# A change to a kernel

A Trainium2 kernel in raw Bass for eight cores. Each change is traced through the code before it is run; then its result is given, and at the end why.

## The inputs

From the reference program:

~~~python
D_MODEL = 1024
BATCH = 1
SEQ = 512
DEPTH = 1
CHUNK = 64
Q_BLOCK = 128
HEAD_DIM = 64
N_HEADS_FOX = D_MODEL // (2 * HEAD_DIM)
N_HEADS_DIFF = D_MODEL // (2 * HEAD_DIM)
FOX_WIDTH = N_HEADS_FOX * HEAD_DIM
DIFF_WIDTH = N_HEADS_DIFF * HEAD_DIM
MIX_WIDTH = FOX_WIDTH + DIFF_WIDTH
DIFF_HALF = HEAD_DIM // 2
IN_PROJ_WIDTH = 3 * FOX_WIDTH + N_HEADS_FOX + 3 * DIFF_WIDTH
REL_BUCKETS = 32
REL_MAX_DIST = 128
PLE_DIM = 256
PEER_HEADS = 8
PEER_N_KEYS = 128
PEER_N_EXPERTS = PEER_N_KEYS * PEER_N_KEYS
PEER_KEY_DIM = 256
PEER_TOPK = 16
PEER_TOKEN_BLOCK = 128
EPS = 1e-6
NEG_INF = -1e30
kernel_name = "fox_diffattn_peer_hybrid_layer"
_drawn_inputs = setup_inputs
def setup_inputs(seed: int = 0) -> dict:
    key = jax.random.key(seed)
    ks = jax.random.split(key, 32)
    nrm = lambda k, shape, scale: jax.random.normal(k, shape, jnp.float32) * scale
    gain = lambda k, shape: 1.0 + 0.1 * jax.random.normal(k, shape, jnp.float32)
    return {
        "x": nrm(ks[0], (BATCH, SEQ, D_MODEL), 1.0),
        "p": nrm(ks[1], (DEPTH, BATCH, SEQ, PLE_DIM), 1.0),
        "mix_norm": gain(ks[2], (DEPTH, D_MODEL)),
        "w_in": nrm(ks[3], (DEPTH, D_MODEL, IN_PROJ_WIDTH), D_MODEL ** -0.5),
        "b_f": 3.0 + 0.5 * jax.random.normal(ks[4], (DEPTH, N_HEADS_FOX), jnp.float32),
        "fox_q_gain": gain(ks[5], (DEPTH, HEAD_DIM)),
        "fox_k_gain": gain(ks[6], (DEPTH, HEAD_DIM)),
        "diff_q_gain": gain(ks[7], (DEPTH, DIFF_HALF)),
        "diff_k_gain": gain(ks[8], (DEPTH, DIFF_HALF)),
        "lambda_q1": nrm(ks[9], (DEPTH, DIFF_HALF), 0.1),
        "lambda_k1": nrm(ks[10], (DEPTH, DIFF_HALF), 0.1),
        "lambda_q2": nrm(ks[11], (DEPTH, DIFF_HALF), 0.1),
        "lambda_k2": nrm(ks[12], (DEPTH, DIFF_HALF), 0.1),
        "diff_sub_gain": gain(ks[13], (DEPTH, HEAD_DIM)),
        "rel_bias_table": nrm(ks[14], (REL_BUCKETS, N_HEADS_DIFF), 0.5),
        "w_out": nrm(ks[15], (DEPTH, MIX_WIDTH, D_MODEL), MIX_WIDTH ** -0.5),
        "peer_norm": gain(ks[16], (DEPTH, D_MODEL)),
        "peer_w_query": nrm(ks[17], (DEPTH, D_MODEL, PEER_HEADS * PEER_KEY_DIM), D_MODEL ** -0.5),
        "peer_sub_keys": nrm(ks[18], (DEPTH, PEER_HEADS, 2, PEER_N_KEYS, PEER_KEY_DIM // 2),
                             (PEER_KEY_DIM // 2) ** -0.5),
        "peer_expert_in": nrm(ks[19], (DEPTH, PEER_N_EXPERTS, D_MODEL), D_MODEL ** -0.5),
        "peer_expert_out": nrm(ks[20], (DEPTH, PEER_N_EXPERTS, D_MODEL), 0.5),
        "ple_norm": gain(ks[21], (DEPTH, D_MODEL)),
        "ple_w_gate": nrm(ks[22], (DEPTH, D_MODEL, D_MODEL), D_MODEL ** -0.5),
        "ple_w_proj": nrm(ks[23], (DEPTH, PLE_DIM, D_MODEL), PLE_DIM ** -0.5),
    }
def setup_inputs(seed=0):
    import zlib
    import numpy as np
    out = dict(_drawn_inputs(seed))
    spreads = {}
    factors = {'lambda_q2': 3.573, 'ple_norm': 3.442}
    for name, (base, spread) in spreads.items():
        noise = np.random.default_rng([zlib.crc32(name.encode()), seed]).standard_normal(out[name].shape)
        drawn = base * np.exp(spread * noise) if base else spread * noise
        out[name] = __import__('jax').numpy.asarray(drawn.astype(out[name].dtype))
    for name, factor in factors.items():
        out[name] = (out[name] * factor).astype(out[name].dtype)
    return out
~~~

## The kernel

This version passes the check below. Parts that the changes do not touch are left out, as marked.

~~~python
from contextlib import ExitStack
import numpy as np
import concourse.bass as bass
from concourse import mybir
ALU = mybir.AluOpType
ACT = mybir.ActivationFunctionType
AX_X = mybir.AxisListType.X
F32 = mybir.dt.float32
F32R = mybir.dt.float32r
U32 = mybir.dt.uint32
CORES = 8
P = 128
SEQ = 512
D = 1024
OWN = SEQ // CORES
# ... lines 16 to 21 left out
TILES = SEQ // P
CHUNKS = D // P
HEAD = 64
HALF = HEAD // 2
HEADS = 8
PAIRS = HEADS // 2
# ... lines 28 to 39 left out
STEPS = HEADS // 2
# ... lines 41 to 47 left out
EPS = 1e-6
# ... lines 49 to 52 left out
K_UNIT = TILES
VD_UNIT = TILES + 2 * PAIRS
# ... lines 55 to 59 left out
LOW_AT = 32
# ... lines 61 to 64 left out
def layer(nc, x_t, x, x_own_t, x_own, consts, own_masks, rows8, cols, peer_rows, lambdas, b_f, bucket_hot, rel_table,
          w_blocks, w_forget, w_q, w_out, w_query, sub_keys, experts, w_gate, w_proj, p_t, out,
          rel_flat):
    with ExitStack() as whole:
        def sem(name):
            return whole.enter_context(nc.semaphore(name))
        at = [(nc.sbuf_base + 31) // 32 * 32]
        def sb(name, shape, dtype=F32):
            size = int(np.prod(shape[1:])) * 4
            t = nc.alloc_sbuf_tensor_at(name, shape, dtype, offset=at[0])
            at[0] += (size + 31) // 32 * 32
            assert at[0] <= nc.sbuf_usable_end, (name, at[0] - nc.sbuf_usable_end)
            return t
        def sb_at(name, shape, offset, end, dtype=F32):
            size = int(np.prod(shape[1:])) * 4
            assert offset + size <= end, (name, offset + size - end)
            return nc.alloc_sbuf_tensor_at(name, shape, dtype, offset=offset)
        banks = whole.enter_context(nc.psum_tensor("banks", [P, 8, 512], F32))
# ... lines 83 to 101 left out
        early_at = at[0]
        w_query0 = sb("w_query0", [P, CHUNKS, 2, 2 * KEY_DIM])
        early_end = at[0]
        fz = sb_at("fz", [HEADS, 6, SEQ], early_at, early_end)
        k_parts = sb_at("k_parts", [P, 2, SEQ], early_at, early_end, F32R)
        q_high = sb_at("q_high", [P, 2, PAIRS, P], early_at + 2 * SEQ * 4, early_end, F32R)
        q_low = sb_at("q_low", [P, PAIRS, P], early_at + 4 * SEQ * 4, early_end, F32R)
        d_mask = sb_at("d_mask", [P, SEQ], early_at + 6 * SEQ * 4, early_end)
        sk_at = at[0]
        sk = sb("sk", [P, ROUNDS, QUARTERS, 2, KEYS])
# ... lines 112 to 117 stand in the diff
        own_forward = sb_at("own_forward", [P, HEADS], sk_at + 2 * SEQ * 4 + P * 8, at[0])
        late_at = at[0]
        nT_hi = sb("nT_hi", [P, CHUNKS, SEQ], F32R)
        nT_lo = sb("nT_lo", [P, CHUNKS, SEQ], F32R)
# ... lines 122 to 125 left out
        near_bias = sb("near_bias", [P, NEAR, HEADS])
# ... lines 127 to 129 left out
        w_f_parts = sb_at("w_f_parts", [P, CHUNKS, P], w_p_at, at[0], F32R)
        gate_at = at[0]
        f_mask = sb("f_mask", [P, SEQ])
        q_hot = sb("q_hot", [P, 2 * PAIRS, P])
        kT = sb("kT", [P, 2, SEQ])
        k_sq_at = at[0]
        k_sq = sb("k_sq", [P, SEQ])
        k_lo = sb_at("k_lo", [P, SEQ], k_sq_at, at[0], F32R)
        k_hi = sb("k_hi", [P, SEQ], F32R)
# ... lines 139 to 144 stand in the diff
        p_sb = sb("p_sb", [P, P_RING, SEQ])
        lam_tmp = sb_at("lam_tmp", [P, 64], p_at, at[0])
        lam_row = sb_at("lam_row", [P, 4 * HALF], p_at + 256, at[0])
        w_f = sb_at("w_f", [P, CHUNKS, HEADS], p_at + 1024, at[0])
        bf = sb_at("bf", [HEADS, 1], p_at + 2048, at[0])
        hot = sb_at("hot", [BUCKETS, REL_COLS], p_at + 2080, at[0])
        table = sb_at("table", [BUCKETS, HEADS], p_at + 2080 + REL_COLS * 4, at[0])
        mean_diag = sb_at("mean_diag", [P, TILES, P], p_at + 3 * SEQ * 4, at[0])
        pT_at = at[0]
        pT = sb("pT", [P, PAIRS, TILES, P])
        q_sq = sb_at("q_sq", [P, 512], pT_at + 2048, at[0])
        q_tok = sb_at("q_tok", [P, 512], pT_at + 4096, at[0])
        n_own = sb_at("n_own", [P, CHUNKS, OWN], pT_at + 6144, at[0])
        q_ms = sb_at("q_ms", [P, 4, 16], pT_at, at[0])
        diag = sb("diag", [P, 2, OWN])
        oT = sb("oT", [P, 2 * PAIRS, OWN])
        o_sq = sb_at("o_sq", [P, PAIRS, OWN], pT_at, at[0])
        wide_at = at[0]
        x_raw = sb("x_raw", [P, CHUNKS, X_AT + SEQ])
        x_sb = sb("x_sb", [P, TILES, D])
        wq_sb = sb_at("wq_sb", [P, CHUNKS, D], wide_at, at[0])
        w_o = sb_at("w_o", [P, CHUNKS, D], wide_at, at[0])
        end = at[0]
        at[0] = late_at
        w_query_late = sb("w_query_late", [P, STEPS - 2, CHUNKS, 2, 2 * KEY_DIM])
        turned_ring = sb_at("turned_ring", [P, 2 * (STEPS - 2), 2 * D], late_at, at[0])
        w_g_late = sb("w_g_late", [P, CHUNKS - EARLY_GATES, D])
# ... lines 172 to 179 left out
        w_query1 = sb("w_query1", [P, CHUNKS, 2, 2 * KEY_DIM])
        query_ring = sb_at("query_ring", [P, 2, 2 * D], at[0] - QUERY_BYTES, at[0])
        w_query_of = [w_query0, w_query1] + [w_query_late[:, k] for k in range(STEPS - 2)]
        w_g_first = sb_at("w_g_first", [P, D], bias_at, w_p_at)
# ... lines 184 to 219 left out
        small_in, x_in = sem("small_in"), [sem(f"x_in{i}") for i in range(TILES)]
# ... lines 221 to 223 left out
        wquery_in = [sem(f"wquery_in{k}") for k in range(STEPS)]
# ... lines 225 to 227 left out
        filled, eps_ready = sem("filled"), sem("eps_ready")
        ones_ready = sem("ones_ready")
        x_sq, x_mean, x_ln, x_ri, own_ri = sem("x_sq"), sem("x_mean"), sem("x_ln"), sem("x_ri"), sem("own_ri")
# ... lines 231 to 237 stand in the diff
        f_done, f_step, c_ready, c_moved = sem("f_done"), sem("f_step"), sem("c_ready"), sem("c_moved")
        f_low = sem("f_low")
# ... lines 240 to 244 left out
        k_squared, k_mean, k_ln, k_inv, k_ready = (sem("k_squared"), sem("k_mean"), sem("k_ln"), sem("k_inv"),
                                                   sem("k_ready"))
        q_parts, k_high_rows, k_low_rows = sem("q_parts"), sem("k_high_rows"), sem("k_low_rows")
        k_low, hot_ready = sem("k_low"), sem("hot_ready")
        s_done, s_far, s_max, s_neg, s_shift = sem("s_done"), sem("s_far"), sem("s_max"), sem("s_neg"), sem("s_shift")
        p_ready, t_inv, diag_ready = sem("p_ready"), sem("t_inv"), sem("diag_ready")
        pT_done, pT_ready, o_done, o_out = sem("pT_done"), sem("pT_ready"), sem("o_done"), sem("o_out")
# ... lines 252 to 268 left out
        QYT_BANK, Y_BANKS, GATE_BANKS, PLE_BANK = 6, (7, 4), (0, 1), 6
        S_BANKS, PT_BANK, PROJ_BANK, MEAN_BANK, O_BANK = (0, 1), 2, 4, 6, 7
# ... lines 271 to 278 stand in the diff
        TURNED_ORDER = (0, 2, 4, 6, 1, 3, 5, 7)
        PICKS_FROM = (0, 1, 8) + tuple(range(TOPK, PICKS, TOPK))
# ... lines 281 to 285 left out
        def tiles_of(n):
            return 1 if n < PAIRS else 2
# ... lines 288 to 292 left out
        def slot_free(engine, b):
            if b < K_BLOCK - 1:
                engine.wait_ge(vf_part, b + 1)
            else:
                engine.wait_ge(proj_done, TILES if b < K_BLOCK else K_UNIT + b - K_BLOCK + 1)
# ... lines 298 to 309 left out
        with nc.Block("layer") as block:
            @block.sync
            def _(sp):
# ... lines 313 to 322 left out
                first_chunks = CHUNKS - RAW_RING * D // (4 * KEY_DIM)
                def load_first_query(first, last):
                    sp.dma_start(w_query0[:, first:last].rearrange("p c s n -> p (c s n)"),
                                 w_query[0][:, first * 4 * KEY_DIM:last * 4 * KEY_DIM]).then_inc(wquery_in[0], 16)
                def load_keys(rnd):
                    half = ROUNDS * QUARTERS * KEYS
                    sp.dma_start(sk[:, rnd].rearrange("p s c n -> p (s c n)"),
                                 sub_keys[:, rnd * half:(rnd + 1) * half]).then_inc(sk_in, 16)
# ... lines 331 to 347 left out
                sp.dma_start(fz[:, 5, :], rows8[:, 0:SEQ]).then_inc(small_in, 16)
                sp.dma_start(bf[:], b_f).then_inc(small_in, 16)
                for i in range(TILES):
                    sp.dma_start(x_sb[:, i, :], x[i * P:(i + 1) * P, :]).then_inc(x_in[i], 16)
                sp.dma_start(n_own[:].rearrange("p c t -> p (c t)"), x_own_t).then_inc(own_in, 16)
                sp.wait_ge(filled, 5)
                for at_row in (0, LOW_AT):
                    sp.dma_start(hot_raw[at_row:at_row + HEADS, :], rows8[:, SEQ:]).then_inc(small_in, 16)
# ... lines 356 to 360 left out
                sp.wait_ge(n_lo, CHUNKS)
# ... lines 362 to 365 left out
                sp.wait_ge(x_sq, TILES)
# ... lines 367 to 372 left out
                for half in range(2):
                    windows = bass.AP(rel_flat.tensor, 0, [[HEADS, OWN], [1, NEAR * HEADS]])
# ... lines 375 to 382 left out
                for b in range(K_BLOCK + 5, BLOCKS):
                    load_block(b)
                    if b < K_BLOCK + 9:
                        load_out_weights(b - K_BLOCK - 5)
                    if b == K_BLOCK + 8:
# ... lines 388 to 408 stand in the diff
                sp.wait_ge(proj_done, UNITS)
                for k in range(2, STEPS):
                    sp.dma_start(w_query_late[:, k - 2].rearrange("p c s n -> p (c s n)"),
                                 w_query[k]).then_inc(wquery_in[k], 16)
# ... lines 413 to 418 left out
            def _(pool):
                nc.gpsimd.memset(w_f_parts[:].bitcast(F32), 0.0).then_inc(filled, 1)
                nc.gpsimd.memset(eps[:], EPS).then_inc(eps_ready, 1)
                nc.gpsimd.memset(ones[:], 1.0).then_inc(ones_ready, 1)
                nc.gpsimd.memset(q_hot[:], 0.0).then_inc(filled, 1)
# ... lines 424 to 431 stand in the diff
                    if b >= SPLIT_RING:
# ... lines 433 to 439 stand in the diff
                                      con[:, MEAN64:MEAN32 + P]).then_inc(hot_ready, 1)
# ... lines 441 to 446 stand in the diff
                    nc.gpsimd.tensor_tensor(k_lo[:], k_sq[:], k_hi[:].bitcast(F32), ALU.subtract).then_inc(k_low, 1)
                    if 1 <= n <= PAIRS:
# ... lines 449 to 457 left out
                for j in range(PICKS):
# ... lines 459 to 462 left out
                    elif j >= FIRST_RING:
# ... lines 464 to 469 left out
                for part, done in enumerate((gathered[(PICKS - 1) % RING], last_out)):
                    nc.gpsimd.indirect_dma_start(out=gathered_rows(PICKS - 1, part * D, (part + 1) * D),
                                                 out_offset=None, in_=experts.rearrange("e (a d) -> (e a) d", a=2),
                                                 in_offset=bass.IndirectOffsetOnAxis(ap=idx_parts[:, part:part + 1],
# ... lines 474 to 479 stand in the diff
                    def product(i, tokens, weight, first, last):
                        return nc.tensor.matmul(banks[:, VF_BANKS[i], :], tokens[:, c, i * P:(i + 1) * P], weight,
# ... lines 482 to 484 left out
                    if c < CHUNKS - 1:
                        for i in range(TILES):
                            product(i, nT_hi, hi, c == 0, False)
                        pe.wait_ge(n_lo, c + 1)
                        for i in range(TILES):
                            product(i, nT_lo, hi, False, False)
                        pe.wait_ge(dve_lo_made, c + 1 if c < 2 else b + 2)
                        for i in range(TILES):
                            t = product(i, nT_hi, lo, False, False)
                        if c % 2:
                            t.then_inc(vf_part, 1)
# ... lines 496 to 498 left out
                    for i in range(TILES):
# ... lines 500 to 502 left out
                def forget_chunk(c):
                    if c == 0:
                        pe.wait_ge(wf_lo, 1)
                    for n in (nT_hi, nT_lo):
                        t = nc.tensor.matmul(banks[:, F_BANK, :], w_f_parts[:, c, :], n[:, c, :],
                                             start=(c == 0 and n is nT_hi), stop=(c == CHUNKS - 1 and n is nT_lo))
                    if c == CHUNKS - 1:
                        t.then_inc(f_done, 1)
                def turn_means():
                    pe.wait_ge(ones_ready, 1)
                    pe.wait_ge(mean_turn, TILES)
                    for i in range(TILES):
                        t = nc.tensor.matmul(banks[:, ROW_BANK, i * P:(i + 1) * P], ones[:], mean_diag[:, i, :],
                                             start=True, stop=True)
                    t.then_inc(mean_rows, 1)
                def wide_chunk(u, c):
                    own = banks[:, PROJ_BANK + u % 2, :]
                    if u < VD_UNIT:
# ... lines 521 to 523 left out
                    if c == 0:
                        if u < K_UNIT + 2:
                            pe.wait_ge(v_out, u - K_UNIT + 1)
                        elif u - 2 < VD_UNIT:
                            pe.wait_ge(k_ready, u - 2 - K_UNIT + 1)
# ... lines 529 to 532 left out
                    first, last = c == 0, c == CHUNKS - 1
                    if u < VD_UNIT:
# ... lines 535 to 537 left out
                    else:
                        i = u % TILES
# ... lines 540 to 545 left out
                def narrow(bank, width, chunks, weight, stationary, n_chunks=CHUNKS, first=0):
                    for c in chunks:
                        for half in range(2):
                            t = nc.tensor.matmul(banks[half * OWN:(half + 1) * OWN, bank, 0:width], stationary(c),
                                                 weight(c, half), start=(c == first), stop=(c == n_chunks - 1))
                    return t
# ... lines 552 to 563 stand in the diff
                    nc.tensor.matmul(banks[:, MEAN_BANK, :], mean, k_lo[:], start=False, stop=True).then_inc(k_mean, 1)
                def pair_scores(n):
                    if n < PAIRS:
# ... lines 567 to 569 left out
                            pe.wait_ge(s_max, n - 1)
                        if n == 0:
                            pe.wait_ge(hot_ready, 2)
# ... lines 573 to 580 stand in the diff
                    m = n - PAIRS
                    for g in range(2):
                        s = slice(g * HEAD, (g + 1) * HEAD)
                        pe.wait_ge(k_low_rows, 2 * m + g + 1)
                        nc.tensor.matmul(banks[:, S_BANKS[g], :], q_high[:, g, m, :], k_parts[:, g, :], start=True,
                                         stop=False)
                        nc.tensor.matmul(banks[:, S_BANKS[g], :], q_low[s, m, :], k_parts[s, g, :], start=False,
                                         stop=True).then_inc(s_done, 1)
                def turn_weights(n):
                    if n >= 2:
                        pe.wait_ge(pT_ready, n - 1)
                    else:
                        pe.wait_ge(v_out, TILES)
                    for g in range(tiles_of(n)):
                        s = score_of(n, g)
                        pe.wait_ge(diag_ready, s + 1)
                        for i in range(TILES):
# ... lines 598 to 605 left out
                def times_values(n, tiles, first, last):
                    m = n % PAIRS
                    at_col = n * OWN
                    for i in tiles:
                        for g in range(2):
                            s = slice(g * OWN, (g + 1) * OWN)
                            t = nc.tensor.matmul(banks[s, O_BANK, at_col:at_col + OWN],
                                                 v_sb[:, i, m * P + g * HEAD:m * P + (g + 1) * HEAD], pT[:, m, i, s],
                                                 start=(first and i == 0), stop=(i == TILES - 1), skip_group_check=True)
                    if last:
                        t.then_inc(o_done, 1)
                def fox_values(n):
                    pe.wait_ge(pT_ready, n + 1)
                    pe.wait_ge(v_out, TILES)
                    if n == 0:
                        pe.wait_ge(q_ready, 6)
                    times_values(n, range(TILES), True, True)
                def diff_values(i):
# ... lines 624 to 630 stand in the diff
                    pe.wait_ge(n_own_ready, 1)
                    pe.wait_ge(own_ri, 1)
# ... lines 633 to 637 left out
                def turn_queries():
# ... lines 639 to 644 left out
                def distances():
                    pe.wait_ge(rel_in, 32)
                    for part in range(REL_COLS // P):
                        t = nc.tensor.matmul(banks[:, REL_BANK, part * HEADS:(part + 1) * HEADS],
                                             hot[:, part * P:(part + 1) * P], table[:], start=True, stop=True)
                    t.then_inc(rel_ps, 1)
                def own_forget():
                    pe.wait_ge(c_ready, 4)
                    nc.tensor.matmul(banks[:, C_BANK, 0:HEADS], own_c[:].rearrange("g a t -> g (a t)"),
                                     con[0:HEADS, IDENT:IDENT + HEADS], start=True, stop=True).then_inc(c_moved, 1)
                    pe.wait_ge(c_moved, 2)
                    nc.tensor.matmul(banks[:, C_BANK, 0:HEADS], con[OWN:P, TURN:TURN + P], own_forward[OWN:P, :],
                                     start=True, stop=True).then_inc(c_moved, 1)
                def own_inverse_rms():
                    pe.wait_ge(con_in, 16)
                    pe.wait_ge(x_ri, 1)
                    nc.tensor.matmul(banks[:, REL_BANK, 0:1], con[OWN:P, TURN:TURN + P], rstd[OWN:P, TILES - 1:TILES],
                                     start=True, stop=True).then_inc(own_ps, 1)
                between = {}
                def after(u, c, step, *args):
                    between.setdefault((u, c), []).append((step, args))
                after(K_UNIT, 1, turn_means)
# ... lines 667 to 684 stand in the diff
                    forget_chunk(c)
                    if c == 1:
                        distances()
                for u in range(K_UNIT, UNITS):
                    for c in range(CHUNKS):
# ... lines 690 to 698 left out
                def project_out(g, chunks):
                    return by_quarters(OUT_BANKS[g], chunks, lambda c, r: w_o[:, c, columns(r)],
                                       lambda c: oT[:, c, g * GROUP:(g + 1) * GROUP], 0, CHUNKS - 1)
# ... lines 702 to 704 left out
                diff_values(TILES - 1)
# ... lines 706 to 730 left out
                                            ident).then_inc(own_turned, 1)
                def own_chunk(g, c):
                    return n2T[:, g, c % 2, quarter(c // 2)]
                def query_step(k):
                    g, rnd = k // ROUNDS, k % ROUNDS
                    pe.wait_ge(wquery_in[2 * rnd], 16 if rnd else 64)
                    pe.wait_ge(wquery_in[2 * rnd + 1], 16 if rnd else 32)
                    if k >= 2:
                        pe.wait_ge(qy_out, k - 1)
                    for j in range(2):
                        pe.wait_ge(own_T, 2 * g + j + 1)
                        t = by_quarters(QY_BANKS[k % 2], range(j, CHUNKS, 2),
                                        lambda c, r: w_query_of[2 * rnd + r // 2][:, c, r % 2, :],
                                        lambda c: own_chunk(g, c), 0, CHUNKS - 1)
# ... lines 745 to 753 left out
                def query_scores(k):
# ... lines 755 to 758 left out
                    elif k == 1:
                        pe.wait_ge(h_ready, 4)
                    for c in range(2):
                        for r in range(QUARTERS):
                            t = nc.tensor.matmul(banks[quarter(r), S_BANKS[k % 2], c * KEYS:(c + 1) * KEYS],
# ... lines 764 to 810 left out
                def gates(g, chunks):
                    pe.wait_ge(wg_in, 48)
                    for c in chunks:
                        pe.wait_ge(own_T, 2 * (GROUPS + g) + c % 2 + 1)
                        t = by_quarters(GATE_BANKS[g], [c], lambda c, r: gate_weights(c)[:, columns(r)],
                                        lambda c: own_chunk(g, c), 0, CHUNKS - 1)
# ... lines 817 to 846 left out
            def _(act):
# ... lines 848 to 861 left out
                for k in range(2):
                    token_high(k)
# ... lines 864 to 870 stand in the diff
                token_high(4)
                high_part(2)
# ... lines 873 to 876 left out
                for i in range(TILES):
# ... lines 878 to 886 left out
                nc.scalar.activation(fz[:, 1, :], banks[0:HEADS, ROW_BANK, :], ACT.Ln).then_inc(row_ri, 1)
# ... lines 888 to 891 left out
                nc.scalar.activation(fz[:, 1, :], fz[:, 0, :], ACT.Abs, bias=bf[:]).then_inc(f_abs, 1)
                act.wait_ge(f_abs, 1)
                nc.scalar.activation(fz[:, 2, :], fz[:, 1, :], ACT.Exp, scale=-1.0).then_inc(f_abs, 1)
                act.wait_ge(f_abs, 2)
                nc.scalar.activation(fz[:, 1, :], fz[:, 2, :], ACT.Ln, bias=1.0).then_inc(f_abs, 1)
# ... lines 897 to 904 left out
                def key_squares(n):
                    act.wait_ge(proj_done, K_UNIT + n + 1)
                    if n:
                        act.wait_ge(k_mean, n)
                    for squares in (k_sq, k_hi):
                        nc.scalar.activation(squares[:], banks[:, PROJ_BANK + n % 2, :], ACT.Square).then_inc(k_squared, 1)
                def key_inverse(n):
                    act.wait_ge(k_mean, n + 1)
                    if n:
                        act.wait_ge(k_ready, n)
                    nc.scalar.activation(k_ri[:], banks[:, MEAN_BANK, :], ACT.Ln).then_inc(k_ln, 1)
                    act.wait_ge(k_ln, n + 1)
                    nc.scalar.activation(k_ri[:], k_ri[:], ACT.Exp, scale=-0.5).then_inc(k_inv, 1)
                def key_high_rows(n):
                    act.wait_ge(k_ready, n + 1)
                    if n > PAIRS:
                        act.wait_ge(s_done, score_of(n))
# ... lines 922 to 924 left out
                def weights(n):
                    for g in range(tiles_of(n)):
                        s = score_of(n, g)
                        act.wait_ge(s_shift, s + 1)
                        nc.scalar.activation(p_sb[:, s % P_RING, :], p_sb[:, s % P_RING, :], ACT.Exp,
                                             bias=shift[:, s:s + 1], accum_out=total[:, s:s + 1]).then_inc(p_ready, 1)
# ... lines 931 to 937 stand in the diff
                    if n < 2 * PAIRS:
# ... lines 939 to 944 stand in the diff
                o_flat = o_sq[:].rearrange("p n t -> p (n t)")
                nc.scalar.activation(o_flat, banks[:, O_BANK, PAIRS * OWN:], ACT.Square).then_inc(sub_sq, 1)
# ... lines 947 to 960 left out
                def query_out(k):
# ... lines 962 to 975 left out
                    nc.scalar.copy(scores[:, k].rearrange("p c n -> p (c n)"),
                                   banks[:, S_BANKS[k % 2], 0:2 * KEYS]).then_inc(sc_out, 1)
# ... lines 978 to 1027 left out
            def _(dve):
# ... lines 1029 to 1033 left out
                def value_out(t, u):
                    dve.wait_ge(proj_done, u + 1)
                    if t == 0:
                        dve.wait_ge(x_ri, 1)
                    if t >= TILES:
                        dve.wait_ge(o_done, PAIRS)
                    bank = PROJ_BANK + u % 2 if t >= TILES else VF_BANKS[t]
                    nc.vector.tensor_scalar(v_sb[:, t % TILES, :], banks[:, bank, :], rstd[:, t % TILES:t % TILES + 1],
                                            None, ALU.mult).then_inc(v_out, 1)
# ... lines 1043 to 1056 left out
                nc.vector.tensor_tensor(w_f_parts[:, :, LOW_AT:LOW_AT + HEADS], w_f[:],
                                        w_f_parts[:, :, 0:HEADS].bitcast(F32), ALU.subtract).then_inc(wf_lo, 1)
# ... lines 1059 to 1062 left out
                nc.vector.tensor_copy(rel_sb[:].rearrange("p c g -> p (c g)"),
                                      banks[:, REL_BANK, 0:REL_COLS // P * HEADS]).then_inc(rel_out, 1)
# ... lines 1065 to 1070 left out
                nc.vector.tensor_tensor(n_own[:], n_own[:], x_raw[:, :, 0:1].to_broadcast([P, CHUNKS, OWN]),
                                        ALU.mult).then_inc(n_own_ready, 1)
                dve.wait_ge(x_sq, TILES)
                nc.vector.tensor_scalar(mean_eps, ssq, 1.0 / D, EPS, ALU.mult, ALU.add).then_inc(x_mean, 1)
                dve.wait_ge(x_mean, 1)
                dve.wait_ge(con_in, 16)
                for i in range(TILES):
                    nc.vector.tensor_scalar(mean_diag[:, i, :], ident, mean_eps[:, i:i + 1], None,
                                            ALU.mult).then_inc(mean_turn, 1)
                for t in range(TILES):
                    value_out(t, t)
# ... lines 1082 to 1093 stand in the diff
                dve.wait_ge(f_low, 1)
                nc.vector.tensor_tensor(fz[:, 0, :], banks[0:HEADS, F_BANK, :], fz[:, 3, :], ALU.add).then_inc(f_step, 1)
# ... lines 1096 to 1114 left out
                dve.wait_ge(f_abs, 3)
# ... lines 1116 to 1124 left out
                dve.wait_ge(filled, 5)
                nc.vector.tensor_scalar(c_rows[0:HEADS], fz[:, 2, :], -1.0, None, ALU.mult).then_inc(c_ready, 1)
                dve.wait_ge(c_ready, 1)
                nc.vector.scalar_tensor_tensor(out=c_rows[LOW_AT:LOW_AT + HEADS], in0=fz[:, 2, :], scalar=-1.0,
                                               in1=c_rows[0:HEADS].bitcast(F32), op0=ALU.mult,
                                               op1=ALU.subtract).then_inc(c_ready, 1)
                for half in range(2):
                    nc.vector.tensor_copy(own_c[:, half, :], fz[:, 2, OWN_AT:SEQ]).then_inc(c_ready, 1)
                dve.wait_ge(c_moved, 1)
                nc.vector.tensor_copy(own_forward[:], banks[:, C_BANK, 0:HEADS]).then_inc(c_moved, 1)
                dve.wait_ge(c_moved, 3)
                for half in range(2):
                    s = slice(half * OWN, (half + 1) * OWN)
                    nc.vector.tensor_copy(c_col[s, :], banks[s, C_BANK, half:HEADS:2]).then_inc(c_moved, 1)
# ... lines 1139 to 1165 left out
                def spread_queries():
                    dve.wait_ge(q_turned, 1)
                    dve.wait_ge(filled, 3)
# ... lines 1169 to 1178 left out
                def key_norm(n):
                    dve.wait_ge(k_inv, n + 1)
                    if 2 <= n < PAIRS + 2:
                        dve.wait_ge(s_done, n - 1)
                    nc.vector.tensor_tensor(kT[:, n % 2, :], banks[:, PROJ_BANK + n % 2, :], k_ri[:],
                                            ALU.mult).then_inc(k_ready, 1)
                def split_queries(part):
                    dve.wait_ge(q_ready, 6)
                    for g in range(2) if part == 0 else ():
                        s = slice(g * HEAD, (g + 1) * HEAD)
                        nc.vector.tensor_copy(q_high[s, g], q_hot[s, PAIRS:, :]).then_inc(q_parts, 1)
                    if part:
                        g = part - 1
                        s, other = slice(g * HEAD, (g + 1) * HEAD), slice((1 - g) * HEAD, (2 - g) * HEAD)
                        dve.wait_ge(q_parts, 2)
                        nc.vector.tensor_tensor(q_low[s], q_hot[s, PAIRS:, :], q_high[s, g].bitcast(F32),
                                                ALU.subtract).then_inc(q_parts, 1)
                        nc.vector.tensor_copy(q_high[other, g], q_high[s, g].bitcast(F32)).then_inc(q_parts, 1)
                def key_low_rows(n):
                    for g in range(2):
                        s, other = slice(g * HEAD, (g + 1) * HEAD), slice((1 - g) * HEAD, (2 - g) * HEAD)
                        dve.wait_ge(k_high_rows, 2 * (n - PAIRS) + g + 1)
                        nc.vector.tensor_tensor(k_parts[other, g, :], kT[s, n % 2, :], k_parts[s, g, :].bitcast(F32),
                                                ALU.subtract).then_inc(k_low_rows, 1)
                def score_max(n, g):
                    s = score_of(n, g)
                    fox_pair = n < PAIRS
                    dve.wait_ge(s_done, s + 1)
                    if s == 0:
                        dve.wait_ge(mask_in, 32)
                    if s >= P_RING:
                        dve.wait_ge(pT_done, s - P_RING + 1)
                    if not fox_pair and g == 0:
                        dve.wait_ge(bias_ready, n - PAIRS + 1)
                    if not fox_pair:
                        near = near_bias[:, :, 2 * (n - PAIRS) + g]
                        farthest = far_top[:, s % P_RING:s % P_RING + 1]
                        nc.vector.tensor_tensor_reduce(out=p_sb[:, s % P_RING, 0:FAR], in0=banks[:, S_BANKS[g], 0:FAR],
                                                       in1=d_mask[:, 0:FAR], scale=1.0, scalar=LOWEST, op0=ALU.add,
                                                       op1=ALU.max, accum_out=farthest).then_inc(s_far, 1)
                        nc.vector.tensor_tensor_reduce(out=p_sb[:, s % P_RING, FAR:], in0=banks[:, S_BANKS[g], FAR:],
                                                       in1=near, scale=1.0, scalar=LOWEST, op0=ALU.add,
                                                       op1=ALU.max, accum_out=top[:, s:s + 1]).then_inc(s_max, 1)
                        dve.wait_ge(s_far, s - PAIRS + 1)
                        dve.wait_ge(s_max, s + 1)
                        nc.vector.tensor_scalar(shift[:, s:s + 1], top[:, s:s + 1], farthest, -1.0, ALU.max,
                                                ALU.mult).then_inc(s_shift, 1)
                        return
                    nc.vector.tensor_tensor_reduce(out=p_sb[:, s % P_RING, :], in0=banks[:, S_BANKS[n % 2], :],
                                                   in1=f_mask[:], scale=1.0, scalar=LOWEST, op0=ALU.add, op1=ALU.max,
                                                   accum_out=top[:, s:s + 1]).then_inc(s_max, 1)
                    dve.wait_ge(s_max, s + 1)
                    nc.vector.tensor_scalar(shift0[:, n:n + 1], top[:, s:s + 1], c_col[:, n:n + 1], -1.0, ALU.add,
                                            ALU.mult).then_inc(s_neg, 1)
                    dve.wait_ge(s_neg, n + 1)
                    nc.vector.tensor_tensor(shift[:, s:s + 1], shift0[:, n:n + 1], c_col[:, n:n + 1],
                                            ALU.add).then_inc(s_shift, 1)
                def weight_diag(n, g):
                    s = score_of(n, g)
                    if s == PAIRS:
                        dve.wait_ge(lam_step, 6)
                    dve.wait_ge(p_ready, s + 1)
                    nc.vector.reciprocal(inv[:, s:s + 1], total[:, s:s + 1]).then_inc(t_inv, 1)
                    dve.wait_ge(t_inv, s + 1)
                    if n < PAIRS:
                        nc.vector.tensor_scalar(p_sb[:, s % P_RING, :], p_sb[:, s % P_RING, :], inv[:, s:s + 1], None,
                                                ALU.mult).then_inc(diag_ready, 1)
                        return
                    if s >= PAIRS + 2:
                        dve.wait_ge(pT_done, s - 1)
                    nc.vector.tensor_scalar(diag[:, s % 2, :], ident2, inv[:, s:s + 1], sign[:], ALU.mult,
                                            ALU.mult).then_inc(diag_ready, 1)
                def weights_out(n):
                    dve.wait_ge(pT_done, score_of(n, tiles_of(n) - 1) + 1)
                    if n >= PAIRS:
# ... lines 1254 to 1285 stand in the diff
                nc.vector.scalar_tensor_tensor(out=oT[:, PAIRS:, :].rearrange("p n t -> p (n t)"),
                                               in0=banks[:, O_BANK, PAIRS * OWN:], scalar=col[:, SUB_G:SUB_G + 1],
# ... lines 1288 to 1315 left out
                def choose(k):
# ... lines 1317 to 1321 left out
                    def each(op, after=(0, 0)):
                        done = []
                        for c in range(2):
                            if after[c]:
                                dve.wait_ge(top_step, after[c])
# ... lines 1327 to 1488 left out
def kernel(x, p, mix_norm, w_in, b_f, fox_q_gain, fox_k_gain, diff_q_gain, diff_k_gain, lambda_q1,
# ... lines 1490 to 1546 left out
    args = [nc.dram_tensor(f"in_{name}", in_maps[0][f"in_{name}"].shape, F32, kind="ExternalInput").ap()
            for name in _PARTS]
    args.append(nc.dram_tensor("out", (P, HALF_D), F32, kind="ExternalOutput").ap())
    args.append(nc.dram_tensor("rel_flat", (REL_COLS, HEADS), F32).ap())
# ... lines 1551 to 1555 left out
~~~

## The check

Each version is built for the chip and then run in the instruction-level simulator with its race detector on. The run must end, and the outputs must be finite and agree with the reference within bounds. A version can fail by a data race, a semaphore race, a deadlock, NaN or inf, wrong values, a read of memory that it has not written, or a refusal by the build. The simulator fills memory that was never written with NaN and refuses most reads of bytes that still belong to an earlier tile.

## Change 1, to the kernel above

~~~diff
--- before.py
+++ after.py
@@ -112,6 +112,7 @@
         x_dup1 = sb_at("x_dup1", [P, D], sk_at, at[0])
         c_rows = sb_at("c_rows", [P, SEQ], sk_at, at[0], F32R)
         hot_raw = sb_at("hot_raw", [LOW_AT + HEADS, PAIRS * P], early_at + 7 * SEQ * 4, early_end)
+        e_rows = sb_at("e_rows", [P, SEQ], early_at + 7 * SEQ * 4, early_end, F32R)
         head_hot = sb_at("head_hot", [P, PAIRS, P], sk_at + SEQ * 4, at[0], F32R)
         own_c = sb_at("own_c", [HEADS, 2, OWN], sk_at + 2 * SEQ * 4, at[0])
         rel_sb = sb_at("rel_sb", [P, REL_COLS // P, HEADS], sk_at + 2 * SEQ * 4 + P * 4, at[0])
@@ -139,6 +140,7 @@
         mean_hi = sb("mean_hi", [P, 2, P], F32R)
         k_ri = sb("k_ri", [P, SEQ])
         ones = sb("ones", [P, P])
+        e_ones = sb("e_ones", [P, P], F32R)
         v_at = at[0]
         v_sb = sb("v_sb", [P, TILES, FOX_WIDTH])
         p_at = at[0]
@@ -231,7 +233,8 @@
         own_ps = sem("own_ps")
         mean_turn, mean_rows, row_ri, eps_rows = sem("mean_turn"), sem("mean_rows"), sem("row_ri"), sem("eps_rows")
         n_hi, n_lo, n_own_ready = sem("n_hi"), sem("n_lo"), sem("n_own_ready")
-        vf_part, f_abs = sem("vf_part"), sem("f_abs")
+        vf_part, f_abs, warmed = sem("vf_part"), sem("f_abs"), sem("warmed")
+        e_zero = sem("e_zero")
         wf_hi, wf_lo = sem("wf_hi"), sem("wf_lo")
         hi_made, lo_made = sem("hi_made"), sem("lo_made")
         dve_lo_made = sem("dve_lo_made")
@@ -271,8 +274,9 @@
         F_BANK, Q_BANK, C_BANK, QT_BANK = 0, 1, 0, 7
         VF_BANKS, ROW_BANK, REL_BANK = (4, 5, 2, 3), 7, 1
         BLOCKS_BESIDE = {0: (6, 7), 1: (8,), 2: (9,), 3: (10,), 4: (11,), 5: (12, 13), 6: (14, 15)}
-        EARLY_CHUNKS = (5, 7)
-        SCORE_AT, TURN_AT = 2, 7
+        EARLY_CHUNK = 5
+        WARM_UP = 12
+        SCORE_AT, TURN_AT = 4, 1
         LIFT_GROUP, TURN_GROUP, MEAN_GROUP = 2, 3, 4
         EMBED_BEFORE = (PICKS - 7, PICKS - 6)
         GATES_BEFORE = range(PICKS - 5, PICKS - 1)
@@ -388,21 +392,19 @@
                         sp.dma_start(w_p[:], w_proj.rearrange("(c p) n -> p c n", p=P)).then_inc(ple_in, 16)
                         sp.dma_start(p_sbT[:], p_t.rearrange("(c p) n -> p c n", p=P)).then_inc(ple_in, 16)
                         sp.wait_ge(c_moved, 5)
-                        sp.wait_ge(hot_ready, 2)
                         load_keys(1)
-                        for c in EARLY_CHUNKS:
-                            load_first_query(c, c + 1)
+                        load_first_query(EARLY_CHUNK, EARLY_CHUNK + 1)
+                sp.wait_ge(s_done, PAIRS)
+                load_keys(0)
                 low_made(sp, BLOCKS - 1)
                 sp.dma_start(w_query1[:, first_chunks:].rearrange("p c s n -> p (c s n)"),
                              w_query[1][:, first_chunks * 4 * KEY_DIM:]).then_inc(wquery_in[1], 16)
-                sp.wait_ge(k_mean, 2 * PAIRS)
-                load_keys(0)
                 sp.wait_ge(proj_done, VD_UNIT)
                 sp.dma_start(w_query1[:, 0:first_chunks].rearrange("p c s n -> p (c s n)"),
                              w_query[1][:, 0:first_chunks * 4 * KEY_DIM]).then_inc(wquery_in[1], 16)
                 sp.wait_ge(s_max, 3 * PAIRS)
-                load_first_query(0, EARLY_CHUNKS[0])
-                load_first_query(EARLY_CHUNKS[0] + 1, EARLY_CHUNKS[1])
+                load_first_query(0, EARLY_CHUNK)
+                load_first_query(EARLY_CHUNK + 1, CHUNKS)
                 gates = w_gate.rearrange("(c p) n -> p c n", p=P)
                 sp.dma_start(w_g_first[:], gates[:, 0, :]).then_inc(wg_in, 16)
                 sp.dma_start(w_g_early[:], gates[:, 1:EARLY_GATES, :]).then_inc(wg_in, 16)
@@ -424,8 +426,11 @@
                 nc.gpsimd.memset(sign[0:OWN], 1.0).then_inc(filled, 1)
                 nc.gpsimd.memset(hot_raw[:], 0.0).then_inc(filled, 1)
                 nc.gpsimd.memset(c_rows[:].bitcast(F32), 0.0).then_inc(filled, 1)
-                pool.wait_ge(filled, 5)
-                nc.gpsimd.memset(head_hot[OWN:P, 0, :].bitcast(F32), 1.0).then_inc(ones_ready, 1)
+                nc.gpsimd.memset(head_hot[:].bitcast(F32), 0.0).then_inc(filled, 1)
+                nc.gpsimd.memset(e_ones[:].bitcast(F32), 0.0).then_inc(filled, 1)
+                pool.wait_ge(filled, 7)
+                for row in (OWN, OWN + LOW_AT):
+                    nc.gpsimd.memset(e_ones[row:row + 1].bitcast(F32), 1.0).then_inc(ones_ready, 1)
                 def low_part(b):
                     pool.wait_ge(hi_made, b + 2)
                     s = slot(b)
@@ -433,7 +438,7 @@
                         slot_free(pool, b - SPLIT_RING)
                     nc.gpsimd.tensor_tensor(w_lo[:, s, :], w_raw[:, b % RAW_RING, :], w_hi[:, s, :].bitcast(F32),
                                             ALU.subtract).then_inc(lo_made, 1)
-                pool.wait_ge(ones_ready, 2)
+                pool.wait_ge(ones_ready, 3)
                 low_part(K_BLOCK)
                 pool.wait_ge(con_in, 16)
                 nc.gpsimd.tensor_copy(mean_hi[:].rearrange("p m q -> p (m q)"),
@@ -441,6 +446,8 @@
                 pool.wait_ge(small_in, 16 * SMALL_LOADS)
                 nc.gpsimd.tensor_copy(head_hot[0:LOW_AT + HEADS].rearrange("g n p -> g (n p)"),
                                       hot_raw[:]).then_inc(hot_ready, 1)
+                pool.wait_ge(hot_ready, 2)
+                nc.gpsimd.memset(e_rows[:].bitcast(F32), 0.0).then_inc(e_zero, 1)
                 low_part(K_BLOCK + 1)
                 for n in range(2 * PAIRS):
                     pool.wait_ge(k_squared, 2 * n + 2)
@@ -474,6 +481,11 @@
                                                                                      axis=0)).then_inc(done, 16)
             @block.tensor
             def _(pe):
+                pe.wait_ge(filled, 1)
+                for k in range(WARM_UP):
+                    t = nc.tensor.matmul(banks[:, ROW_BANK, :], w_f_parts[:, 0, :],
+                                         w_f_parts[:, 0:4, :].rearrange("p c n -> p (c n)"), start=True, stop=True)
+                t.then_inc(warmed, 1)
                 def value_chunk(c):
                     b, s = c // 2, slice(c % 2 * 512, (c % 2 + 1) * 512)
                     hi, lo = w_hi[:, slot(b), s], w_lo[:, slot(b), s]
@@ -552,12 +564,11 @@
                 def key_means(n):
                     if n == 0:
                         pe.wait_ge(eps_rows, 2)
-                        pe.wait_ge(ones_ready, 2)
+                        pe.wait_ge(ones_ready, 3)
                         pe.wait_ge(hot_ready, 1)
                     else:
                         pe.wait_ge(k_ln, n)
-                    nc.tensor.matmul(banks[:, MEAN_BANK, :], head_hot[OWN:P, 0, :], c_rows[OWN:P, :], start=True,
-                                     stop=False)
+                    nc.tensor.matmul(banks[:, MEAN_BANK, :], e_ones[:], e_rows[:], start=True, stop=False)
                     pe.wait_ge(k_low, n + 1)
                     mean = mean_hi[:, n // PAIRS, :]
                     nc.tensor.matmul(banks[:, MEAN_BANK, :], mean, k_hi[:], start=False, stop=False)
@@ -573,8 +584,7 @@
                             pe.wait_ge(c_moved, 5)
                             pe.wait_ge(q_ready, 6)
                         nc.tensor.matmul(banks[:, S_BANKS[n % 2], :], q_hot[:, n, :], keys, start=True, stop=False)
-                        nc.tensor.matmul(banks[:, S_BANKS[n % 2], :], head_hot[0:LOW_AT + HEADS, n, :],
-                                         c_rows[0:LOW_AT + HEADS, :], start=False, stop=True).then_inc(s_done, 1)
+                        nc.tensor.matmul(banks[:, S_BANKS[n % 2], :], head_hot[:, n, :], c_rows[:], start=False, stop=True).then_inc(s_done, 1)
                         return
                     pe.wait_ge(s_max, score_of(n))
                     pe.wait_ge(q_parts, 6)
@@ -624,7 +634,7 @@
                     pe.wait_ge(pT_ready, 2 * PAIRS)
                     pe.wait_ge(v_out, TILES + i + 1)
                     if i == 0:
-                        pe.wait_ge(o_out, PAIRS)
+                        pe.wait_ge(o_out, 1)
                     for n in range(PAIRS, 2 * PAIRS):
                         times_values(n, [i], n == PAIRS, i == TILES - 1 and n == 2 * PAIRS - 1)
                 def queries():
@@ -667,18 +677,25 @@
                 after(K_UNIT, 3, own_inverse_rms)
                 after(K_UNIT, 7, queries)
                 after(K_UNIT, 7, key_means, 0)
-                after(K_UNIT + 1, 2, own_forget)
-                after(K_UNIT + 1, 7, turn_queries)
+                after(K_UNIT + 1, 5, own_forget)
+                after(K_UNIT + 2, 1, turn_queries)
                 for n in range(2 * PAIRS):
                     u = K_UNIT + n
                     if n:
                         after(u + 1, 3, key_means, n)
-                    after(u + 2, (0 if n else 2) if n < PAIRS else SCORE_AT, pair_scores, n)
-                    after(u + 2, (6 if n else 7) if n < PAIRS else TURN_AT, turn_weights, n)
-                    if n < PAIRS:
+                    if n == 0:
+                        after(u + 2, 5, pair_scores, n)
+                        after(u + 3, 1, turn_weights, n)
+                        after(u + 3, 6, fox_values, n)
+                    elif n < PAIRS:
+                        after(u + 2, 0, pair_scores, n)
+                        after(u + 2, 6, turn_weights, n)
                         after(u + 3, 0, fox_values, n)
-                after(VD_UNIT + 2, 0, diff_values, 0)
-                after(VD_UNIT + 2, 6, diff_values, 1)
+                    else:
+                        after(u + 2, SCORE_AT, pair_scores, n)
+                        after(u + 3, TURN_AT, turn_weights, n)
+                after(VD_UNIT + 2, 5, diff_values, 0)
+                after(VD_UNIT + 3, 0, diff_values, 1)
                 after(VD_UNIT + 3, 5, diff_values, 2)
                 for c in range(CHUNKS):
                     value_chunk(c)
@@ -864,7 +881,7 @@
                     first_high(k)
                 token_high(2)
                 act.wait_ge(wf_in, 16)
-                act.wait_ge(filled, 1)
+                act.wait_ge(warmed, 1)
                 nc.scalar.copy(w_f_parts[:, :, 0:HEADS], w_f[:]).then_inc(wf_hi, 1)
                 high_part(1)
                 token_high(3)
@@ -931,7 +948,7 @@
                 for n in range(2 * PAIRS + 1):
                     if n < 2 * PAIRS:
                         key_squares(n)
-                    if n:
+                    if n > 1:
                         weights(n - 1)
                     for b in BLOCKS_BESIDE.get(n, ()):
                         high_part(b)
@@ -939,6 +956,8 @@
                         key_inverse(n)
                     if n == 0:
                         query_inverse()
+                    if n == 1:
+                        weights(0)
                     if PAIRS <= n < 2 * PAIRS:
                         key_high_rows(n)
                 act.wait_ge(o_done, PAIRS + 1)
@@ -1082,12 +1101,12 @@
                 dve.wait_ge(own_ps, 1)
                 nc.vector.tensor_copy(own_r, banks[:, REL_BANK, 0:1]).then_inc(own_ri, 1)
                 dve.wait_ge(mean_rows, 1)
-                dve.wait_ge(filled, 5)
-                nc.vector.tensor_scalar(c_rows[OWN:OWN + 1], banks[OWN:OWN + 1, ROW_BANK, :], EPS, None,
+                dve.wait_ge(e_zero, 1)
+                nc.vector.tensor_scalar(e_rows[OWN:OWN + 1], banks[OWN:OWN + 1, ROW_BANK, :], EPS, None,
                                         ALU.mult).then_inc(eps_rows, 1)
                 dve.wait_ge(eps_rows, 1)
-                nc.vector.scalar_tensor_tensor(out=c_rows[OWN + LOW_AT:OWN + LOW_AT + 1], in0=banks[OWN:OWN + 1, ROW_BANK, :],
-                                               scalar=EPS, in1=c_rows[OWN:OWN + 1].bitcast(F32), op0=ALU.mult,
+                nc.vector.scalar_tensor_tensor(out=e_rows[OWN + LOW_AT:OWN + LOW_AT + 1], in0=banks[OWN:OWN + 1, ROW_BANK, :],
+                                               scalar=EPS, in1=e_rows[OWN:OWN + 1].bitcast(F32), op0=ALU.mult,
                                                op1=ALU.subtract).then_inc(eps_rows, 1)
                 dve.wait_ge(f_done, 1)
                 nc.vector.tensor_copy(fz[:, 3, :], banks[LOW_AT:LOW_AT + HEADS, F_BANK, :]).then_inc(f_low, 1)
@@ -1254,32 +1273,38 @@
                         dve.wait_ge(o_done, n - PAIRS + 1)
                     nc.vector.tensor_copy(pT[:, n % PAIRS].rearrange("p i t -> p (i t)"),
                                           banks[:, PT_BANK + n % 2, :]).then_inc(pT_ready, 1)
-                def fox_out(n):
-                    dve.wait_ge(o_done, n + 1)
-                    nc.vector.tensor_copy(oT[:, n, :], banks[:, O_BANK, n * OWN:(n + 1) * OWN]).then_inc(o_out, 1)
+                def fox_out():
+                    dve.wait_ge(o_done, PAIRS)
+                    nc.vector.tensor_copy(oT[:, 0:PAIRS, :].rearrange("p n t -> p (n t)"),
+                                          banks[:, O_BANK, 0:PAIRS * OWN]).then_inc(o_out, 1)
+                def pair_weights(n):
+                    for g in range(tiles_of(n)):
+                        score_max(n, g)
+                    for g in range(tiles_of(n)):
+                        weight_diag(n, g)
                 key_norm(0)
                 scale_queries()
                 sign_of_tiles()
                 spread_queries()
-                for n in range(1, 2 * PAIRS + 1):
-                    if 1 <= n <= 2 * PAIRS:
-                        for g in range(tiles_of(n - 1)):
-                            score_max(n - 1, g)
-                        for g in range(tiles_of(n - 1)):
-                            weight_diag(n - 1, g)
-                    if n < 2 * PAIRS:
-                        key_norm(n)
-                    if 1 <= n <= 2 * PAIRS:
-                        if n == 2 * PAIRS:
-                            value_out(TILES, VD_UNIT)
-                        weights_out(n - 1)
-                        if n <= PAIRS:
-                            fox_out(n - 1)
-                    if 1 <= n < PAIRS:
+                key_norm(1)
+                pair_weights(0)
+                weights_out(0)
+                split_queries(0)
+                for n in range(2, 2 * PAIRS):
+                    pair_weights(n - 1)
+                    key_norm(n)
+                    if n >= PAIRS:
+                        key_low_rows(n)
+                    weights_out(n - 1)
+                    if n < PAIRS:
                         split_queries(n - 1)
-                    if PAIRS <= n < 2 * PAIRS:
-                        key_low_rows(n)
-                for t in range(1, TILES):
+                    if n == PAIRS + 1:
+                        fox_out()
+                value_out(TILES, VD_UNIT)
+                pair_weights(2 * PAIRS - 1)
+                value_out(TILES + 1, VD_UNIT + 1)
+                weights_out(2 * PAIRS - 1)
+                for t in range(2, TILES):
                     value_out(TILES + t, VD_UNIT + t)
                 dve.wait_ge(sub_ri, 1)
                 dve.wait_ge(scaled, 3)
~~~

### Trace

1. The hunks, in order:
- `e_rows` (F32R) is added at `early_at + 7 * SEQ * 4`, over `hot_raw`.
- `e_ones`, [P, P] F32R, adds 512 bytes per partition.
- Semaphores `warmed` and `e_zero` are added.
- `EARLY_CHUNKS = (5, 7)` becomes `EARLY_CHUNK = 5`. `WARM_UP` is 12. `SCORE_AT`, `TURN_AT` become 4, 1.
- SP: the `hot_ready` wait goes, one early query chunk is loaded instead of two, `load_keys(0)` moves behind `s_done`, and the late query loads become (0, 5) and (6, 8).
- Pool: `head_hot` and `e_ones` are cleared (`filled` to 7), two one-rows are set (`ones_ready` to 3), and `e_rows` is cleared (`e_zero`).
- PE: 12 warm-up matmuls into bank 7, `key_means` on `e_ones`/`e_rows`, fox scores over 128 rows, `o_out` wait 4 to 1, and new `after` places.
- ACT: waits on `warmed`; `weights(0)` moves behind `key_inverse(1)`.
- DVE: epsilon rows go to `e_rows`, `fox_out` becomes one copy, and the pair loop is reordered.

2. Early region. `w_query0` is 8 chunks, and `load_first_query` takes 4 * KEY_DIM columns per chunk. The four blocks `w_query[0]` to `w_query[3]` share 2048 query columns, so a chunk is 512 floats, 2048 bytes, equal to SEQ * 4. Chunks 0-1 hold `k_parts`, 2-3 `q_high`, 4 `q_low`, 5 `fz[:, 5]`, 6 `d_mask`, 7 `hot_raw`/`e_rows`. Could chunk 7's load now meet `e_rows` still in use? It is issued in `load_first_query(EARLY_CHUNK + 1, CHUNKS)` behind `sp.wait_ge(s_max, 3 * PAIRS)`. That is 12, all 4 fox and 8 diff scores, and each needs its key mean first. Closed. Chunk 5 alone follows `c_moved` 5, behind the forget chain.

3. Increment count on `wquery_in[0]`. Before: chunk 5, chunk 7, (0, 5), (6, 7), which is 4 DMAs of 16, 64. After: chunk 5, `load_first_query(0, EARLY_CHUNK)`, `load_first_query(EARLY_CHUNK + 1, CHUNKS)`, which is 3 DMAs, 48. Is the consumer's count changed? `query_step` reads `pe.wait_ge(wquery_in[2 * rnd], 16 if rnd else 64)` and no hunk touches it. For k = 0, rnd = 0 the wait asks for 64.

4. Could something else supply the missing 16? The old four printed calls give exactly the 64 of the passing wait. The late loop runs `for k in range(2, STEPS)` into `wquery_in[2]` and `[3]`. The `w_query1` loads go to `wquery_in[1]`, two of them, 32, matching the other wait. A hidden fifth load would have been surplus in the old code; nothing printed suggests one. All 8 chunks are loaded by the three calls, so the data is complete but the count stops at 48. The PE queue stops at query step 0.

5. `load_keys(0)` writes 1024 floats, 4096 bytes, at `sk_at`: `c_rows` and `head_hot`. Is a reader left? Both are read by fox scores, the fourth of which raises `s_done` to 4, the new wait. `key_means` now reads `e_ones` and `e_rows`. Closed. `load_keys(1)` covers `own_c`, `rel_sb`, `own_forward`; it keeps `c_moved` 5 and no longer shares bytes with any `hot_ready` product.

6. Pool fills. `filled` was 5 after `c_rows`; `head_hot` and `e_ones` make 7, and `pool.wait_ge(filled, 7)` precedes the one-rows and, through `ones_ready` 3, the copy into `head_hot`. Full-height fox scores then read zeros in rows 40-127 of both operands. `hot_ready` 2 orders the copy out of `hot_raw` before the `e_rows` clear, and DVE waits `e_zero` before writing rows 64 and 96. The ones in `e_ones` sit at rows 64 and 96, so the epsilon sum is unchanged. PE waits `eps_rows` 2 and `ones_ready` 3. Closed.

7. Warm-up. The moving operand is 4 * 128 = 512 columns, one bank, as the Trainium skill's PSUM page demands. It reads `w_f_parts` after `filled` 1. ACT's overwrite waits `warmed` 1, incremented by the last matmul; matmuls complete in order on PE by the TensorE page. Closed.

8. Pair pipeline, with K_UNIT = 4, VD_UNIT = 12, UNITS = 16. Does `key_norm(1)` before `pair_weights(0)` form a cycle? It needs `k_inv` 2, hence `key_means(1)` at unit 6, chunk 3. Of `k_ready`, unit 6 needs only 1. ACT does `key_inverse(1)` before `weights(0)`, so `key_inverse(1)` does not wait on `s_shift` first. No cycle. Middle trip n = 5: PE at unit 11 needs `k_ready` 6, which follows `pair_weights(4)`, whose scores are at unit 10, chunk 4. It comes before `weights_out(4)`, whose turn is at unit 11, chunk 1. Closed.

9. Last trip. `pair_scores(7)` is at unit 13, chunk 4; `turn_weights(7)` at unit 14, chunk 1; `diff_values(0)` at unit 14, chunk 5. `value_out(5)` precedes `weights_out(7)` on DVE and needs `proj_done` 14, units 0 to 13, already passed. Closed.

10. `fox_out` waits `o_done` 4 and raises `o_out` once; `diff_values(0)` waits for 1 before writing bank 7 again. `fox_values(3)` at unit 10 is the last earlier write, so no bank conflict arises. Any other waiter on `o_out` would be in left-out lines.

11. Weighing. The orderings of `e_rows`, `head_hot`, bank 7 and the reordered loops close. The space growth is 512 bytes and its total cannot be formed. The `wquery_in[0]` shortfall, 48 against 64, is certain on every schedule. PE should wait for ever at the first query step, with everything behind the queries held up. The forecast is a hang.

Verdict before the run: it deadlocks (chance of passing: 3 in 100).

### Result

The version deadlocked.

~~~text
DeadlockException: Deadlock detected!
simulate(): machine quiescent with 17 timeline(s) still parked — deadlock:
  core 0 I-1504: parked on SemWait { wait: SyncWait { sync_type: semaphore, id: 126, ant_name: Some("wquery_in0"), wait_mode: sem_ge_imm, wait_value: Some(64), wait_reg: None }, receive_overhead_ns: 12 }
  core 0 I-2411: parked on SemWait { wait: SyncWait { sync_type: semaphore, id: 219, ant_name: Some("qy_ps"), wait_mode: sem_ge_imm, wait_value: Some(1), wait_reg: None }, receive_overhead_ns: 4 }
  core 0 I-249: parked on SemWait { wait: SyncWait { sync_type: semaphore, id: 251, ant_name: Some("added"), wait_mode: sem_ge_imm, wait_value: Some(1), wait_reg: None }, receive_overhead_ns: 0 }
  core 0 I-2973: parked on SemWait { wait: SyncWait { sync_type: semaphore, id: 223, ant_name: Some("sc_ps"), wait_mode: sem_ge_imm, wait_value: Some(1), wait_reg: None }, receive_overhead_ns: 7 }
[cut]
~~~

## Trying a fix

Steps 3 and 4 found this fault. The message parks core 0 on `wquery_in0` with wait_value 64, the constant in `query_step`, while the three printed loads supply 48; `qy_ps`, `sc_ps` and `added` are also parked, and the list is cut.

~~~diff
--- before.py
+++ after.py
@@ -751,5 +751,5 @@
                 def query_step(k):
                     g, rnd = k // ROUNDS, k % ROUNDS
-                    pe.wait_ge(wquery_in[2 * rnd], 16 if rnd else 64)
+                    pe.wait_ge(wquery_in[2 * rnd], 16 if rnd else 48)
                     pe.wait_ge(wquery_in[2 * rnd + 1], 16 if rnd else 32)
                     if k >= 2:
~~~

Three loads of 16 reach exactly 48 and cover chunks 0 to 7, so the patched wait ends and still means that all of `w_query0` has landed. `w_query1` keeps two loads and its 32. The space total is unchanged. The risk is a second fault behind the hang: a left-out waiter on `o_out`, `filled` or `sk_in`, or a race in code after the queries. The run got as far as the queries, which favours a pass. Chance of passing: 85 in 100.

The patched version passed the check.

The pass confirms that 48 is reachable and that no second fault showed behind the hang in the simulator; the patched version was not run on a chip. The patch cures the fault: the wait still asks for the full count of all three loads. It gives up nothing of the change and adds no order. The cause and patch rest on printed lines; the left-out waiters named in the forecast raised no failure.

## Why change 1 failed

The deciding rule is the code's own arithmetic: a wait for at least a count never ends when its threshold is above the sum of all increments. Before the change the four loads gave exactly the count that `query_step` asks for. The Trainium skill's page on debugging hangs lists an unsatisfiable semaphore wait as a cause of hangs, so a chip would hang too (not run).

The trace in hindsight. The forecast was right; steps 3 and 4 decided it. One phrase in step 5 is false: `load_keys(1)` starts 4096 bytes past `sk_at`, where `head_hot` ends, so it never shared bytes with a `hot_ready` product; the removed `hot_ready` wait guarded `hot_raw` against the early load of chunk 7. The forecast does not rest on it. The first run settles the doubt in step 4 about an unseen further load. The patched version's pass, with the rest of the change in place, agrees in the simulator with steps 5 to 10, which found no second fault. Step 10 left other waiters on `o_out` to left-out lines. Step 8 used values of K_UNIT, VD_UNIT and UNITS; the first two follow from `TILES` and `PAIRS`, while UNITS = 16 rests on a left-out line.

To carry over. When a change merges or splits DMA loads that share a semaphore, recount 16 per remaining `dma_start` and compare the sum with every wait on that semaphore, including waits outside the diff.
